# A change to a kernel

A Trainium2 kernel in Tile for eight cores. Each change is traced through the code before it is run; then its result is given, and at the end why.

## The inputs

From the reference program:

~~~python
D_MODEL = 1024
BATCH = 1
SEQ = 1024
DEPTH = 2
D_MIX = 1024
W_GRP = D_MIX // 4
HEAD_DIM = 64
N_HEADS = W_GRP // HEAD_DIM
NSA_DK = 64
CMP_STRIDE = 16
CMP_BLOCK = 2 * CMP_STRIDE
CMP_HIDDEN = 128
SEL_BLOCK = 64
N_SEL = 16
WINDOW = 512
Q_BLOCK = 128
REL_BUCKETS = 32
REL_MAX_EXACT = REL_BUCKETS // 2
REL_MAX_DIST = 128
SGU_CHUNK = 128
CONV_WIDTH = 31
RWKV_LORA = 32
RWKV_GN_EPS = 64e-5
RWKV_SHIFT_W = 3 * W_GRP + 2 * RWKV_LORA
PLE_DIM = 256
NORM_EPS = 1e-6
NEG = -1e30
FORCE = 1e4
PROJ_WIDTHS = [
    W_GRP, NSA_DK, NSA_DK, NSA_DK, NSA_DK, NSA_DK, NSA_DK, 3 * N_HEADS, W_GRP,
    W_GRP, W_GRP, W_GRP,
    W_GRP, W_GRP, W_GRP,
    RWKV_SHIFT_W, W_GRP,
]
N_IN = sum(PROJ_WIDTHS)
kernel_name = "hybrid_nsa_gmlp_conformer_rwkv7_block"
_drawn_inputs = setup_float32
def setup_float32(seed: int = 0) -> dict:
    key = jax.random.key(0)
    ks = iter(jax.random.split(key, 40))
    nrm = lambda shape, s=1.0: s * jax.random.normal(next(ks), shape, jnp.float32)
    D, L, C, H = DEPTH, RWKV_LORA, W_GRP, N_HEADS
    return {
        "x": nrm((BATCH, SEQ, D_MODEL)),
        "p": nrm((DEPTH, BATCH, SEQ, PLE_DIM)),
        "rel_bias": nrm((REL_BUCKETS, N_HEADS), 0.5),
        "w_in": nrm((D, D_MODEL, N_IN), D_MODEL ** -0.5),
        "w_out": nrm((D, D_MIX, D_MODEL), D_MIX ** -0.5),
        "g_pre": 1.0 + nrm((D, D_MODEL), 0.05),
        "g_post": 1.0 + nrm((D, D_MODEL), 0.05),
        "nsa_pos": nrm((D, 2, CMP_BLOCK, NSA_DK), 0.1),
        "nsa_w1": nrm((D, 2, CMP_BLOCK * NSA_DK, CMP_HIDDEN), (CMP_BLOCK * NSA_DK) ** -0.5),
        "nsa_w2": nrm((D, 2, CMP_HIDDEN, NSA_DK), CMP_HIDDEN ** -0.5),
        "sgu_ln_g": 1.0 + nrm((D, C), 0.05),
        "sgu_ln_b": nrm((D, C), 0.02),
        "sgu_w": nrm((D, H, SGU_CHUNK, SGU_CHUNK), SGU_CHUNK ** -0.5),
        "sgu_b": 1.0 + nrm((D, H, SGU_CHUNK), 0.05),
        "conv_w": nrm((D, CONV_WIDTH, C), CONV_WIDTH ** -0.5),
        "conv_b": nrm((D, C), 0.02),
        "conv_ln_g": 1.0 + nrm((D, C), 0.05),
        "conv_ln_b": nrm((D, C), 0.02),
        "conv_pw": nrm((D, C, C), C ** -0.5),
        "conv_pw_b": nrm((D, C), 0.02),
        "rwkv_mu": jax.random.uniform(next(ks), (D, RWKV_SHIFT_W), jnp.float32),
        "rwkv_w0": -2.0 + nrm((D, C), 1.0),
        "rwkv_w_up": nrm((D, L, C), 0.5 * L ** -0.5),
        "rwkv_a0": nrm((D, C), 0.1),
        "rwkv_a_up": nrm((D, L, C), 0.5 * L ** -0.5),
        "rwkv_k_k": 0.85 + nrm((D, C), 0.05),
        "rwkv_k_a": 1.0 + nrm((D, C), 0.05),
        "rwkv_r_k": nrm((D, H, HEAD_DIM), 0.1),
        "rwkv_gn_g": 1.0 + nrm((D, C), 0.05),
        "rwkv_gn_b": nrm((D, C), 0.02),
        "ple_proj": nrm((D, PLE_DIM, D_MODEL), PLE_DIM ** -0.5),
        "ple_gate": nrm((D, D_MODEL, D_MODEL), D_MODEL ** -0.5),
    }
def setup_float32(seed=0):
    import zlib
    import numpy as np
    out = dict(_drawn_inputs(seed))
    spreads = {}
    factors = {'nsa_pos': 3.336,
     'sgu_ln_g': 3.616,
     'sgu_ln_b': 8.0,
     'conv_b': 3.284,
     'conv_ln_b': 6.59,
     'conv_pw_b': 4.051,
     'rwkv_k_k': 3.085,
     'rwkv_gn_b': 4.047}
    for name, (base, spread) in spreads.items():
        noise = np.random.default_rng([zlib.crc32(name.encode()), seed]).standard_normal(out[name].shape)
        drawn = base * np.exp(spread * noise) if base else spread * noise
        out[name] = __import__('jax').numpy.asarray(drawn.astype(out[name].dtype))
    for name, factor in factors.items():
        out[name] = (out[name] * factor).astype(out[name].dtype)
    return out
def setup_inputs():
    return {k: jnp.asarray(v).astype(jnp.bfloat16) for k, v in setup_float32(0).items()}
~~~

## The kernel

This version passes the check below. Parts that the changes do not touch are left out, as marked.

~~~python
import math
import numpy as np
import ml_dtypes
import concourse.bass as bass
import concourse.tile as tile
from concourse import mybir
from concourse.kernels.custom_comms.mesh import tile_mesh_allgather_device
F32 = mybir.dt.float32
BF = mybir.dt.bfloat16
ACT = mybir.ActivationFunctionType
ALU = mybir.AluOpType
AX = mybir.AxisListType
GROUPS = [list(range(8))]
NEG = -1e30
NC = 8
SHIFT = 1040
VL = 2176
E05 = math.exp(-0.5)
GC = math.sqrt(2.0 / math.pi)
def input_shard_spec():
    a = ("core_a", "core_b", "hbm")
    return {"x": (None, a, None), "p": (None, None, a, None)}
def _bucket(n):
    n = np.maximum(n, 0)
    nf = np.maximum(n, 16).astype(np.float32)
    large = 16 + (np.log(nf / np.float32(16)) / np.float32(math.log(8.0)) * np.float32(16)).astype(np.int32)
    large = np.minimum(large, 31)
    return np.where(n < 16, n, large)
# ... lines 29 to 51 left out
def kernel(tc, ins, outs):
# ... lines 53 to 69 left out
    vec_d = nc.dram_tensor("vec_d", [4, VL], BF)
    from contextlib import ExitStack
    with ExitStack() as es:
        cp = es.enter_context(tc.tile_pool(name="cp", bufs=1))
        wp = es.enter_context(tc.tile_pool(name="wp", bufs=1))
        sp = es.enter_context(tc.tile_pool(name="sp", bufs=1))
        pr_ = es.enter_context(tc.tile_pool(name="pr", bufs=3, space=bass.MemoryType.PSUM))
        pa_ = es.enter_context(tc.tile_pool(name="pa", bufs=1, space=bass.MemoryType.PSUM))
        po = es.enter_context(tc.tile_pool(name="po", bufs=1, space=bass.MemoryType.PSUM))
        pb_ = es.enter_context(tc.tile_pool(name="pb", bufs=1, space=bass.MemoryType.PSUM))
        pw_ = es.enter_context(tc.tile_pool(name="pw", bufs=1, space=bass.MemoryType.PSUM))
        def mr_(shape=(128, 512), dt=F32, name="mr"):
            return alloc(pr_, shape, dt, "r", name, 3)
        aflip = [0]
        def mm(shape=(128, 512), dt=F32, name="mm"):
            aflip[0] ^= 1
            return (ma if aflip[0] else mc)(shape, dt, name)
        def ma(shape=(128, 512), dt=F32, name="mm"):
            return alloc(pa_, shape, dt, "a", name, 1)
        def mc(shape=(128, 512), dt=F32, name="mm"):
            return alloc(pa_, shape, dt, "c", name, 1)
        def mo(shape=(128, 512), dt=F32, name="mo"):
            return alloc(po, shape, dt, "po", name, 1)
        wb = [0]
        F2S = []
        def mw(shape=(128, 512), dt=F32, name="mw"):
            wb[0] = 1
            return alloc(pw_, shape, dt, "w", name, 1)
        def mb(shape=(128, 512), dt=F32, name="mb"):
            return alloc(pb_, shape, dt, "b", name, 1)
        ALIAS = {"x1": "every2", "xin": "mix", "tz": "NMQ", "rk": "sq", "DT": "sq", "x1T": "hT", "ysq": "sq", "bon": "lw", "every0": "every2", "mT": "hd", "hal": "kk0", "tc_": "cvt0", "pph": "TT", "zs": "TT", "zm": "NMQ", "swT": "sw", "k1": "Kt"}
        def t_(shape, dt, name):
            return alloc(sp, shape, dt, ALIAS.get(name, name), name, 1)
        HOP = {"PE": 0.18, "DVE": 0.13, "ACT": 0.13, "POOL": 0.13, "SP": 1.0, "CC": 0.3}
# ... lines 104 to 109 left out
        def alloc(pool, shape, dt, tag, name, bufs):
            t = pool.tile(list(shape), dt, tag=tag, name=name) if bufs == 1 else pool.tile(list(shape), dt, tag=tag, bufs=bufs, name=name)
            key = t[:].name
            hist = slots.setdefault(tag, [])
            if len(hist) >= bufs:
                old = hist[-bufs]
                e = max(wr.get(old, (0.0, ""))[0], rd.get(old, 0.0)) + 0.15
                wr[key] = (e, "")
            hist.append(key)
            return t
        def is_ap(x):
            return hasattr(x, "space") and hasattr(x, "name") and hasattr(x, "free_size")
        class Op:
            def __init__(self, eng, name, fn, a, k, pin=True):
                self.t0 = None
                self.eng, self.opname, self.fn, self.a, self.k, self.pin = eng, name, fn, a, k, pin
                aps = [x for x in list(a) + [v for n, v in k.items() if n not in ("accum_out", "out")] if is_ap(x)]
                outs_ = [k[n] for n in ("out", "accum_out") if n in k and is_ap(k[n])]
                if "out" not in k and aps:
                    outs_.append(aps[0])
                    aps = aps[1:]
                self.w, self.r = outs_, aps
                self.wn = [x.name for x in outs_]
                self.rn = [x.name for x in aps]
                self.dur = self.cost()
            def as_(self, t, suffix):
                self.wn = [n + suffix if n == t[:].name else n for n in self.wn]
                return self
# ... lines 138 to 173 left out
            def start(self):
                return max(free[self.eng], self.ready())
# ... lines 176 to 200 left out
            def emit(self):
                r = self.fn(*self.a, **self.k)
                if self.pin:
                    tc.keep_in_program_order(r)
                if self.eng == "POOL":
                    lastpool[0] = r.ins
        class Gather(Op):
            def __init__(self, out_, in_, stream=None):
                self.t0 = None
                self.eng, self.o, self.i, self.stream = "POOL", out_, in_, stream
                self.wn, self.rn = [out_.name], [in_.name]
                self.dur = 0.1
            def commit(self, s):
                free["POOL"] = s + 0.1
                rd[self.i.name] = max(rd.get(self.i.name, 0.0), s + 1.0)
                nb = 2.0
                for d in self.o.shape:
                    nb *= d
                b = max(dmaq[0], s + 0.6)
                dmaq[0] = b + nb / 360e3
                wr[self.o.name] = (dmaq[0] + 1.3, "CC")
            def emit(self):
                with tc.issue_after(lastpool[0]):
                    tile_mesh_allgather_device(tc, self.o, self.i, "R p f -> S p R f", replica_groups=GROUPS, stream=self.stream)
        def gather(o, i, stream=None):
            return Gather(o, i, stream)
        class need:
            def __init__(self, L, f):
                self.L, self.f = L, f
            def ok(self):
                return any(g in self.L.done for g in self.f.split("|"))
        class Pin:
            def __init__(self, eng, name):
                self._e, self._n = eng, name
            def __getattr__(self, n):
                f = getattr(self._e, n)
                return lambda *a, **k: Op(self._n, n, f, a, k)
        V, S, G, T, Q = Pin(nc.vector, "DVE"), Pin(nc.scalar, "ACT"), Pin(nc.gpsimd, "POOL"), Pin(nc.tensor, "PE"), Pin(nc.sync, "SP")
        dma = Q.dma_start
        def rsqrt(out_, in_, n):
            yield G.tensor_tensor(out_, in_, mhalf[:, 0:n], ALU.pow)
        x_sb = sp.tile([128, 1024], F32, name="x_sb")
        xin = t_([128, 1024], BF, "xin")
        CB = cp.tile([128, cb.shape[1]], BF, name="CB")
        CBa = cp.tile([128, 384], BF, name="CBa")
        smalls = [cp.tile([12, 128], BF, name=f"small{i}") for i in range(2)]
        tapsm = [cp.tile([64, 128], BF, name=f"tapsm{i}") for i in range(2)]
        IDb = CBa[:, 0:128]
        ANTI = CBa[:, 128:256]
        M_LT, M_LE = CB[:, 0:128], CB[:, 128:256]
        LEV = [CB[:, 640 + 128 * j: 768 + 128 * j] for j in range(7)]
        LEVT = [CB[:, 512:640]]
        rb = cp.tile([33, 4], BF, name="rb")
        ones = cp.tile([128, 128], BF, name="ones")
        mhalf = cp.tile([128, 8], F32, name="mhalf")
        every1 = cp.tile([128, 16, 514], BF, name="every1")
        Sall = cp.tile([128, 8, 2, 64], BF, name="Sall")
        cat = cp.tile([65, 128], BF, name="cat")
        pay = cp.tile([128, 514], BF, name="pay")
        pay2 = cp.tile([128, 384], BF, name="pay2")
        S0 = cp.tile([128, 2, 128], BF, name="S0")
        hid = cp.tile([128, 2, 64], BF, name="hid")
        vc = cp.tile([64, 65], BF, name="vc")
        kcT = cp.tile([97, 64], BF, name="kcT")
        qS = cp.tile([97, 4, 128], BF, name="qS")
        qW = cp.tile([97, 4, 128], BF, name="qW")
        wkS = cp.tile([97, 8, 128], BF, name="wkS")
        wkW = cp.tile([97, 5, 128], BF, name="wkW")
        zE = cp.tile([128, 7, 128], BF, name="zE")
        everyZ = cp.tile([128, 9, 7], BF, name="everyZ")
        zl = cp.tile([128, 7], BF, name="zl")
        halfid = cp.tile([128, 64], BF, name="halfid")
        SM = [cp.tile([128, 12], F32, name=f"sm{i}") for i in range(2)]
        SMB = [cp.tile([128, 64], BF, name=f"smb{i}") for i in range(2)]
        CF = cp.tile([128, cf.shape[1]], F32, name="CF")
        C_EX, C_IN, C_SU, W2 = CF[:, 0:128], CF[:, 128:256], CF[:, 256:384], CF[:, 384:386]
        WMK = CB[:, 1536:1664]
        SHM = CBa[:, 256:384]
        hkR = cp.tile([128, 4, 2, 128], BF, name="hkR")
        hkc_ = cp.tile([64, 4, 128], BF, name="hkc")
        oh_s = wp.tile([33, VL], BF, tag="Wg", name="oh_s")
        vec_s = wp.tile([4, VL], BF, tag="Wp", name="vec_s")
        ROWSA = [("rwkv_mu", 832), ("rwkv_k_k", 256), ("rwkv_k_a", 256)]
        ROWSB = [("rwkv_r_k", 256), ("rwkv_gn_g", 256), ("rwkv_gn_b", 256), ("sgu_ln_g", 256), ("sgu_ln_b", 256),
                 ("conv_ln_g", 256), ("conv_ln_b", 256), ("g_post", 1024)]
        PIECES = (("WR", 0, 2444, 3276), ("WA", 0, 0, 908), ("Wo", 512, 3276, 3532), ("Wo", 0, 1676, 2188),
# ... lines 287 to 289 left out
        LY = [Layer(), Layer()]
# ... lines 291 to 294 left out
        def walloc(L, i, t):
            w = {"WR": 832, "WA": 908, "Wo": 1024, "Wg": 1024}[t]
            if t == "WR":
                big = alloc(wp, [128, 6656], BF, "WR", f"WR{i}", 1)
                L.wt[t] = big[:, 0:8 * 832].rearrange("p (k c) -> p k c", k=8)
            else:
                L.wt[t] = alloc(wp, [128, 8, w], BF, t, f"{t}w{i}", 1)[:]
        def loadw(i, n, step=1):
            L = LY[i]
            t, o, a, b = PIECES[n]
            wsrc = ins["w_in"][i].rearrange("(k p) n -> p k n", p=128)
            for k0 in range(0, 8, step):
                yield dma(L.wt[t][:, k0:k0 + step, o:o + b - a], wsrc[:, k0:k0 + step, a:b])
        def loadrows(i, spec, tag):
            L = LY[i]
            tot = sum(w for _, w in spec)
            rows = alloc(wp, [128, tot], BF, tag, f"{tag}{i}", 1)
            c0 = 0
            for nm, w in spec:
                L.P[nm] = rows[:, c0:c0 + w]
                c0 += w
                a = ins[nm][i]
                src = a.rearrange("a b -> (a b)") if len(a.shape) == 2 else a
                yield dma(L.P[nm], src.unsqueeze(0).to_broadcast([128, src.shape[0]]))
        def load_lora(i):
            lo = alloc(wp, [65, 512], BF, "lora", f"lora{i}", 1)
            yield G.memset(lo[:], 0.0)
            yield dma(lo[0:32, 0:256], ins["rwkv_w_up"][i, :, :])
            yield dma(lo[32:64, 256:512], ins["rwkv_a_up"][i, :, :])
            yield dma(lo[64:65, 0:256], ins["rwkv_w0"][i, :].unsqueeze(0))
            yield dma(lo[64:65, 256:512], ins["rwkv_a0"][i, :].unsqueeze(0))
            LY[i].lo = lo
        def load_w1(i):
            L = LY[i]
            L.w1 = alloc(wp, [128, 32, 128], BF, "w1", f"w1_{i}", 1)
            for a in range(2):
                for q in range(0, 32, 8):
                    yield dma(L.w1[64 * a:64 * a + 64, q:q + 8, :], ins["nsa_w1"][i, a].rearrange("(q d) n -> d q n", d=64)[:, q:q + 8, :])
            L.w2t = cp.tile([128, 2, 64], BF, name=f"w2_{i}")
            yield dma(L.w2t[:], ins["nsa_w2"][i].rearrange("a p d -> p a d"))
            L.pos = t_([64, 64], BF, "pos")
            yield dma(L.pos[:], ins["nsa_pos"][i].rearrange("a q d -> (a q) d"))
        def load_misc(i):
            L = LY[i]
# ... lines 339 to 351 left out
        def load_out(i, which):
            L = LY[i]
            tag, nm = (("Wo", "w_out"), ("Wg", "ple_gate"))[which]
            t = alloc(wp, [128, 8, 1024], BF, tag, f"{nm}{i}", 1)
            for k in range(8):
                yield dma(t[:, k, :], ins[nm][i].rearrange("(k p) n -> p k n", p=128)[:, k, :])
            if which:
                L.Wgt = t
            else:
                L.Wout = t
        def Wc(L, k, c0, c1):
            for (t, o, a, b) in PIECES:
                if a <= c0 and c1 <= b:
                    return L.wt[t][:, k, c0 - a + o:c1 - a + o]
            raise ValueError(c0)
        def proj(L, c0, w, lhs, p_, col=0):
            for k in range(8):
                yield T.matmul(p_[:, col:col + w], lhs(k), Wc(L, k, c0, c0 + w), start=k == 0, stop=k == 7)
            return p_
        def mkgate(L, j, src):
            tt = t_([128, 256], F32, f"gtmp{int(j > 0)}")
            yield S.activation(tt[:], src, ACT.Tanh, scale=0.5)
            yield V.scalar_tensor_tensor(L.gate[:, j, :], tt[:], 1.0, src, ALU.add, ALU.mult)
        def Rgen(i):
            L = LY[i]
            P = L.P
# ... lines 378 to 380 left out
            for n in range(2):
                yield S.activation(mr_()[:], x_sb[:, 512 * n:512 * n + 512], ACT.Square, scale=1.0 / 32, accum_out=ss[:, n:n + 1])
            ms = t_([128, 1], F32, "ms")
            rs = t_([128, 1], F32, "rs")
# ... lines 385 to 393 left out
            for n in range(2):
# ... lines 395 to 397 left out
                else:
                    yield S.activation(h[:, cs], x_sb[:, cs], ACT.Copy, scale=rs[:])
            for n in range(2):
                pt = mr_((128, 4, 128), BF)
# ... lines 402 to 405 left out
                else:
                    for k in range(4, 8):
                        yield S.activation(hT[:, k, 32:160], pt[:, k - 4, :], ACT.Copy, scale=SM[i][:, k:k + 1])
            L.done.add("hT0")
            hal = t_([128, 8, 32], BF, "hal")
            yield V.tensor_copy(hal[:], hT[:, :, 128:160])
            yield gather(every0[:, 1:9].rearrange("p r k t -> p r (k t)"), hal[:].rearrange("p k t -> p (k t)"))
            yield need(LY[0], "ms")
            L.gate = t_([128, 4, 256], BF, "gate")
            L.mix = t_([128, 1024], BF, "mix")
            L.done.add("hT")
            L.done.add("ex0")
            own = lambda k: hT[:, k, 32:160]
            yield need(L, "ld_WR")
            yield need(L, "ld_rowsA")
            zA, zB = mr_(), mr_()
            yield from proj(L, 2444 + 768, 64, own, zA, 0)
            yield from proj(L, 2444 + 256, 512, own, zB, 0)
            yield from proj(L, 2444, 256, own, zA, 64)
            zs = t_([128, 832], BF, "zs")
            zm = t_([128, 832], BF, "zm")
# ... lines 427 to 463 left out
            for b in (0, 1):
                yield T.matmul(xr[:, 128 * b:128 * b + 128], zE[:, b, :], IDb, start=False, stop=b == 1, skip_group_check=True)
            yield S.activation(cat[0:32, :], plor[0:32, :], ACT.Tanh)
            yield S.copy(cat[32:64, :], plor[32:64, :])
            r_, k_, v_ = xs[:, 0:256], xs[:, 256:512], xs[:, 512:768]
# ... lines 469 to 472 left out
            tz = t_([128, 512], F32, "tz")
            yield S.activation(tz[:, 0:256], pl[:, 0:256], ACT.Tanh, scale=0.5)
            yield S.activation(tz[:, 256:512], pl[:, 256:512], ACT.Tanh, scale=0.5)
            sq = t_([128, 256], F32, "sq")
            yield S.activation(sq[:], kk0[:], ACT.Square)
            yield S.copy(xs[:, 256:768], xk[:])
            yield S.copy(xs[:, 0:256], xr[:, 0:256])
# ... lines 480 to 503 left out
            exn = t_([128, 256], BF, "exn")
            yield S.activation(exn[:], pe[:, 256:512], ACT.Exp, scale=-1.0)
            kk = t_([128, 4, 64], BF, "kk")
            yield V.tensor_tensor(kk[:], kk0[:].rearrange("p (h d) -> p h d", h=4), rn[:].unsqueeze(2).to_broadcast([128, 4, 64]), ALU.mult)
# ... lines 508 to 518 left out
            TT = t_([128, 2, 4, 128], BF, "TT")
# ... lines 520 to 525 left out
            XX, LT = [], []
# ... lines 527 to 550 left out
            NMQ = t_([128, 4, 3, 128], BF, "NMQ")
            MV = t_([128, 4, 64], BF, "MV")
# ... lines 553 to 556 left out
            DT = t_([128, 2, 128], F32, "DT")
            def nmq(hh):
                j, s = hh // 2, hh % 2
                sl = slice(64 * s, 64 * s + 64)
                p_ = mr_((128, 3, 128))
                yield T.matmul(p_[:, 0, :], TT[sl, j, 2, :], TT[sl, j, 1, :], start=True, stop=True)
                yield T.matmul(p_[:, 1:3, :], TT[sl, j, 3, :], TT[sl, j, 0:2, :], start=True, stop=True)
                yield V.tensor_tensor(NMQ[:, hh].rearrange("p a b -> p (a b)"), p_[:].rearrange("p a b -> p (a b)"), CB[:, 128:512], ALU.mult)
# ... lines 565 to 625 left out
            GH = t_([128, 2, 2, 2, 64], BF, "GH")
# ... lines 627 to 677 left out
            ysq = t_([128, 256], F32, "ysq")
            yield S.activation(ysq[:], py[:].rearrange("p h d -> p (h d)"), ACT.Square)
            ve = t_([128, 4], F32, "gve")
            yield V.tensor_reduce(ve[:], ysq[:].rearrange("p (h d) -> p h d", h=4), AX.X, ALU.add)
# ... lines 682 to 698 left out
            for n in range(2):
                cs = slice(512 * n, 512 * n + 512)
                yield S.activation(junk[:, cs], os_[n][:], ACT.Square, scale=1.0 / 32, accum_out=s2[:, n:n + 1])
                if n == 1:
                    yield V.scalar_tensor_tensor(ms[:], s2[:, 0:1], 1e-6, s2[:, 1:2], ALU.add, ALU.add)
# ... lines 704 to 729 left out
            for n in range(2):
                cs = slice(512 * n, 512 * n + 512)
                p_ = pgs[n]
                yield S.activation(th[:, cs], p_[:], ACT.Tanh, scale=0.5)
                yield V.tensor_tensor(th[:, cs], th[:, cs], L.pph[:, cs], ALU.mult)
                if i == 0:
# ... lines 736 to 744 left out
        def bonus(i):
            L = LY[i]
# ... lines 747 to 760 left out
            yield G.tensor_tensor(bon[:], bon[:], P["rwkv_gn_b"], ALU.add)
            yield G.tensor_tensor(bon[:], bon[:], L.gate[:, 3, :], ALU.mult)
            L.gg = t_([128, 256], BF, "gg")
            yield G.tensor_tensor(L.gg[:], P["rwkv_gn_g"], L.gate[:, 3, :], ALU.mult)
            L.done.add("bon")
        def lnorm(L, dst, src, gk, bk, eps, nm):
            st = t_([128, 6], F32, nm + "st")
            yield V.bn_stats(st[:], src)
            ag = t_([128, 2], F32, nm + "ag")
            yield V.bn_aggr(ag[:], st[:])
            ve = t_([128, 1], F32, nm + "ve")
            yield V.tensor_scalar(ve[:], ag[:, 1:2], eps, None, ALU.add)
            rv = t_([128, 1], F32, nm + "rv")
            yield from rsqrt(rv[:], ve[:], 1)
            t0 = t_([128, 256], BF, nm + "t0")
            yield V.tensor_scalar(t0[:], src, ag[:, 0:1], rv[:], ALU.subtract, ALU.mult)
            yield V.tensor_tensor(t0[:], t0[:], L.P[gk], ALU.mult)
            yield V.tensor_tensor(dst, t0[:], L.P[bk], ALU.add)
        def F1gen(i):
            L = LY[i]
            P = L.P
            yield need(L, "hT")
            hT = L.hT
            own = lambda k: hT[:, k, 32:160]
            yield need(L, "ld_WA")
            WA = L.wt["WA"]
            pk = mm((128, 384))
            for (c0, w, col) in ((256, 128, 0), (384, 64, 128), (512, 64, 256)):
                for k in range(8):
                    yield T.matmul(pk[0:w, col:col + 128], WA[:, k, c0:c0 + w], own(k), start=k == 0, stop=k == 7)
            yield S.copy(pay[:, 0:128], pk[:, 0:128])
            yield S.copy(pay[0:64, 128:384], pk[0:64, 128:384])
            pv = yield from proj(L, 448, 460, own, mm())
            yield S.copy(pay[:, 384:448], pv[:, 0:64])
            yield S.copy(pay[:, 449:513], pv[:, 128:192])
            yield gather(every1[:, 7:15, :], pay[:], stream="kv")
            L.done.add("kv")
            thg = t_([128, 12], F32, "thg")
            yield S.activation(thg[:], pv[:, 192:204], ACT.Tanh, scale=0.5)
            gts = t_([128, 4, 3], F32, "gts")
            yield from mkgate(L, 0, pv[:, 204:460])
            yield V.tensor_scalar(gts[:].rearrange("p h b -> p (h b)"), thg[:], 1.0, 0.5, ALU.add, ALU.mult)
            pq = mm((64, 4, 128))
            for hh in range(4):
                for k in range(8):
                    yield T.matmul(pq[:, hh, :], WA[:, k, 64 * hh:64 * hh + 64], own(k), start=k == 0, stop=k == 7)
            yield S.mul(qS[0:64], pq[:], 0.125)
            yield V.tensor_copy(qW[0:64], qS[0:64])
# ... lines 809 to 814 left out
            def neg_rows(mx, q):
                nm = t_([128, 4], BF, "nm" + sfx)
                yield V.tensor_scalar(nm[:], mx, -1e29, -1.0, ALU.max, ALU.mult)
                pr = mk((97, 4, 128))
                for hh in range(4):
                    yield T.matmul(pr[96:97, hh, :], nm[:, hh:hh + 1], IDb, start=True, stop=True)
                yield S.copy(q[96:97].rearrange("p a b -> p (a b)"), pr[96:97].rearrange("p a b -> p (a b)"))
            def finish(po_, br, dst):
                den = t_([128, 4], F32, "den" + sfx)
                yield V.tensor_scalar(den[:], po_[:, :, 64], 1e-30, None, ALU.max)
                yield V.reciprocal(den[:], den[:])
                yield V.tensor_tensor(den[:], den[:], gts[:, :, br], ALU.mult)
                yield V.tensor_tensor(dst, po_[:, :, 0:64], den[:].unsqueeze(2).to_broadcast([128, 4, 64]), ALU.mult)
            def hk(hs, j):
                a = hkR[:, hs, j, :]
                return a.rearrange("p a b -> p (a b)") if hs.stop - hs.start == 1 else a
# ... lines 831 to 847 left out
                def pv_(pT, m):
                    for hh in range(4):
                        yield T.matmul(pob[:, hh, :], pT[:, hh, :], vchunk(m), start=(m == 0 and hh == 0),
                                 stop=(m == nch - 1 and hh == 3), skip_group_check=True)
# ... lines 852 to 865 left out
                yield from pv_(*prev)
                if hook is not None:
                    yield from hook()
                yield from finish(pob, br, dst)
            return neg_rows, finish, smax, sexp
        def SELgen(i):
            L = LY[i]
            yield need(L, "F1a")
            neg_rows, finish, smax, sexp = attn_tools(L, ma, "s")
            yield V.tensor_copy(wkS[0:64], every1[0:64, bass.ds(pid, 8), 128:256])
            wvS = t_([128, 8, 65], BF, "wvS")
            yield G.tensor_copy(wvS[:], every1[:, bass.ds(pid, 8), 384:449])
            yield need(LY[0], "hk0")
            mx8 = t_([128, 4, 2], F32, "mx8")
            mx = t_([128, 4], F32, "mx")
            yield from smax(qS, wkS, 8, [((hh,), half, 4 * half, 4 * half + 4) for hh in range(4) for half in range(2)], mx8)
            yield V.tensor_reduce(mx[:], mx8[:], AX.X, ALU.max)
            yield from neg_rows(mx[:], qS)
            L.ys = t_([128, 4, 64], F32, "yt")
            yield from sexp(1, qS, wkS, lambda m: wvS[:, m, :], 8, mo((128, 4, 65)), L.ys[:], [ma])
            L.done.add("sel")
        def CWgen(i):
            L = LY[i]
            yield need(L, "F1a")
            neg_rows, finish, smax, sexp = attn_tools(L, mc, "c")
            yield need(L, "ld_w1")
            pos = L.pos
            pt = mc((128, 64), BF)
            yield T.transpose(pt[0:64, 0:64], pos[:, :], CBa[0:64, 0:64])
            yield S.copy(every1[0:64, 15, 0:32], pt[0:64, 0:32])
            pt2 = mc((128, 64))
            yield T.matmul(pt2[64:128, 0:32], pos[:, :], CBa[0:64, 32:64], start=True, stop=True)
            yield S.copy(every1[64:128, 15, 0:32], pt2[64:128, 0:32])
            hz = t_([128, 2, 64], F32, "hz")
            hth = t_([128, 2, 64], F32, "hth")
            posb = t_([128, 2], F32, "posb")
            w1, w2t = L.w1, L.w2t
            for a in range(2):
                sl = slice(64 * a, 64 * a + 64)
                ph = mc((128, 2, 72))
                kv = every1[sl, 7:16, 0:128].rearrange("p r (n q) -> p r n q", q=16)
                for part in range(2):
                    for q in range(16):
                        yield T.matmul(ph[:, part], w1[sl, 16 * part + q, :], kv[:, :, :, q], start=q == 0, stop=q == 15)
                yield V.tensor_copy(posb[:, a:a + 1], ph[:, 0, 64:65])
                yield V.tensor_tensor(posb[:, a:a + 1], posb[:, a:a + 1], ph[:, 1, 65:66], ALU.add)
                yield V.tensor_scalar(hz[:, a, 0:63], ph[:, 0, 0:63], posb[:, a:a + 1], None, ALU.add)
                yield V.tensor_tensor(hz[:, a, 0:63], hz[:, a, 0:63], ph[:, 1, 1:64], ALU.add)
                yield S.activation(hth[:, a, 0:63], hz[:, a, 0:63], ACT.Tanh, scale=0.5)
                yield V.scalar_tensor_tensor(hid[:, a, 0:63], hth[:, a, 0:63], 1.0, hz[:, a, 0:63], ALU.add, ALU.mult)
            yield S.copy(wkW[0:64], every1[0:64, 3:16][:, bass.ds(pid, 5), 256:384])
            wv = t_([128, 5, 65], BF, "wv")
            yield G.tensor_copy(wv[:], every1[:, 3:16][:, bass.ds(pid, 5), 449:514])
            pkc = mc((128, 128))
            yield T.matmul(pkc[0:64, 0:64], w2t[:, 0, :], hid[:, 0, :], start=True, stop=True)
            yield T.matmul(pkc[0:64, 64:128], hid[:, 1, :], w2t[:, 1, :], start=True, stop=True)
            yield S.mul(kcT[0:64, :], pkc[0:64, 0:64], 0.5)
            yield S.mul(vc[:, 0:64], pkc[0:64, 64:128], 0.5)
            L.done.add("hid")
            yield need(LY[0], "hk0")
            J64 = CBa[0:64, 192:256]
            hkc = hkc_
            pm = mc((128, 4, 64))
            for hh in range(4):
                yield T.matmul(pm[:, hh, :], qS[0:64, hh, :], kcT[0:64, :], start=True, stop=False)
                yield T.matmul(pm[:, hh, :], hkc[:, hh, :], J64, start=False, stop=True)
            mxc = t_([128, 4], F32, "mxc")
            yield V.tensor_reduce(mxc[:], pm[:], AX.X, ALU.max)
            yield from neg_rows(mxc[:], qW)
            pc = mc((128, 512))
            yield T.matmul(pc[0:64, :], J64, hkc[:].rearrange("p h t -> p (h t)"), start=True, stop=False)
            yield T.matmul(pc[0:64, :], kcT[:], qW[:].rearrange("p h t -> p (h t)"), start=False, stop=True)
            ptc = t_([64, 4, 128], BF, "ptc")
            yield S.activation(ptc[:].rearrange("p h t -> p (h t)"), pc[0:64, :], ACT.Exp)
            poc = mc((128, 4, 65))
            for hh in range(4):
                yield T.matmul(poc[:, hh, :], ptc[:, hh, :], vc[:], start=True, stop=True)
            ya = t_([128, 4, 64], F32, "ya")
            yw = t_([128, 4, 64], F32, "yw")
            yield from finish(poc, 0, ya[:])
            mxw = t_([128, 4, 2], F32, "mxw")
            mx = t_([128, 4], F32, "mxc")
            spw = [((hh,), 0, 1, 5) for hh in range(4)] + [((0, 1, 2, 3), 1, 0, 1)]
            yield from smax(qW, wkW, 5, spw, mxw)
            yield V.tensor_reduce(mx[:], mxw[:], AX.X, ALU.max)
            yield from neg_rows(mx[:], qW)
            fl = lambda t: t[:].rearrange("p h d -> p (h d)")
            def hook():
                if "sel" in L.done:
                    yield V.tensor_tensor(ya[:], ya[:], L.ys[:], ALU.add)
                    yield V.tensor_tensor(fl(ya), fl(ya), L.gate[:, 0, :], ALU.mult)
                    L.done.add("yag")
            yield need(L, "pyd")
            yield from sexp(2, qW, wkW, lambda m: wv[:, m, :], 5, mc((128, 4, 65)), yw[:], [mr_], hook)
            g0 = L.gate[:, 0, :]
            if "yag" in L.done:
                yield V.tensor_tensor(fl(yw), fl(yw), g0, ALU.mult)
                yield V.tensor_tensor(L.mix[:, 0:256], fl(yw), fl(ya), ALU.add)
            else:
                yield V.tensor_tensor(ya[:], ya[:], yw[:], ALU.add)
                yield need(L, "sel")
                yield V.tensor_tensor(ya[:], ya[:], L.ys[:], ALU.add)
                yield V.tensor_tensor(L.mix[:, 0:256], fl(ya), g0, ALU.mult)
            L.done.add("F1")
        def F2gen(i):
            L = LY[i]
            P = L.P
            yield need(L, "hT")
            hT = L.hT
            own = lambda k: hT[:, k, 32:160]
            yield need(L, "ld_Wo")
            pzd = yield from proj(L, 3276, 256, own, mb())
            yield from mkgate(L, 3, pzd[:, 0:256])
            L.done.add("zd")
            yield need(L, "halo")
            xc = t_([128, 2, 160], BF, "xc")
            for c in range(2):
                gl = mb((128, 2, 160))
                for n in range(2):
                    c0 = 1676 + 256 * n + 128 * c
                    for k in range(8):
                        yield T.matmul(gl[:, n, :], Wc(L, k, c0, c0 + 128), hT[:, k, :], start=k == 0, stop=k == 7)
                tt = t_([128, 160], F32, "ctmp")
                yield S.activation(tt[:], gl[:, 1, :], ACT.Tanh, scale=0.5)
                yield V.scalar_tensor_tensor(xc[:, c, :], tt[:], 1.0, gl[:, 0, :], ALU.add, ALU.mult)
            L.done.add("lo0")
            xc2 = t_([128, 2, 2, 160], BF, "xc2")
            yield V.memset(xc2[64:128, :, :, 159:160], 0.0)
            yield V.tensor_copy(xc2[0:64, :, 0, :], xc[0:64, :, :])
            yield V.tensor_copy(xc2[64:128, :, 1, 0:159], xc[64:128, :, 1:160])
            yield S.copy(xc2[64:128, :, 0, 0:159], xc[0:64, :, 1:160])
            yield S.copy(xc2[0:64, :, 1, :], xc[64:128, :, :])
            yield need(L, "dg")
            yield need(L, "ld_misc")
            dg = L.dg
            pcv = mb((128, 256))
            for c in range(2):
                cs = slice(128 * c, 128 * c + 128)
                yield T.matmul(pcv[:, cs], ones[0:1, :], P["conv_b"][:, cs], start=True, stop=False, skip_group_check=True)
                for g in (2 * c, 2 * c + 1):
                    for pair in range(16):
                        yield T.matmul(pcv[:, 64 * g:64 * g + 64], xc2[:, c, g % 2, 2 + 2 * pair:130 + 2 * pair], dg[:, g, pair, :],
                                       start=False, stop=pair == 15 and g % 2 == 1, skip_group_check=True)
            L.done.add("dgfree")
            yc = t_([128, 256], BF, "yc")
            yield from lnorm(L, yc[:], pcv[:, 0:256], "conv_ln_g", "conv_ln_b", 1e-5, "cv")
            L.done.add("pcv")
            F2S[1] = 0.0
            tc_ = t_([128, 256], BF, "tc_")
            yield S.activation(tc_[:], yc[:], ACT.Tanh, scale=0.5)
            yield V.scalar_tensor_tensor(yc[:], tc_[:], 1.0, yc[:], ALU.add, ALU.mult)
            yield need(L, "F2b")
            pt = mw((128, 2, 128), BF)
            for c in range(2):
                yield T.transpose(pt[:, c, :], yc[:, 128 * c:128 * c + 128], IDb)
            ycT = t_([128, 2, 128], BF, "ycT")
            yield S.mul(ycT[:], pt[:], 0.5)
            pw = mw((128, 256))
            yield T.matmul(pw[:], ones[0:1, :], P["conv_pw_b"], start=True, stop=False)
            for c in range(2):
                yield T.matmul(pw[:], ycT[:, c, :], L.cpw[:, c, :], start=False, stop=c == 1)
            yield need(L, "g2")
            yield V.tensor_tensor(L.mix[:, 512:768], pw[:], L.gate[:, 2, :], ALU.mult)
            wb[0] = 0
            L.done.add("F2")
            if i == 0:
                yield need(L, "ld_sm1")
                yield from smprep(1, mw)
                yield from tapprep(1, mw)
                L.done.add("sm1")
            F2S[1] = 0.3
            pt = mw((128, 2, 128), BF)
            for k in range(2):
                yield T.transpose(pt[:, k, :], L.pin[:, 128 * k:128 * k + 128], IDb)
            pT_ = t_([128, 2, 128], BF, "pT_")
            yield S.copy(pT_[:].rearrange("p a b -> p (a b)"), pt[:].rearrange("p a b -> p (a b)"))
            wb[0] = 0
            yield need(L, "F3")
            L.pph = t_([128, 1024], BF, "pph")
            for n in range(2):
                q_ = (ma, mc)[n]()
                for k in range(2):
                    yield T.matmul(q_[:], pT_[:, k, :], L.Wp[:, k, 512 * n:512 * n + 512], start=k == 0, stop=k == 1)
                yield S.mul(L.pph[:, 512 * n:512 * n + 512], q_[:], 0.5)
            L.done.add("pph")
        def F2bgen(i):
            L = LY[i]
            P = L.P
            yield need(L, "hT")
            yield need(L, "zd")
            hT = L.hT
            own = lambda k: hT[:, k, 32:160]
            yield need(L, "ld_misc")
            pt = mw((128, 4, 128), BF)
            for hh in range(4):
                yield T.transpose(pt[:, hh, :], L.sw[:, hh, :], IDb)
            swT = t_([128, 4, 128], BF, "swT")
            yield V.tensor_tensor(swT[:], pt[:], M_LE.unsqueeze(1).to_broadcast([128, 4, 128]), ALU.mult)
            wb[0] = 0
            yield need(L, "ld_Wg")
            pz = mw()
            yield from proj(L, 908, 256, own, pz, 0)
            yield from proj(L, 1164, 256, own, pz, 256)
            uvs = t_([128, 1024], F32, "tg")
            uvr, sqv = uvs[:, 0:512], uvs[:, 512:1024]
            yield S.activation(sqv, pz[:], ACT.Square)
            yield S.copy(uvr, pz[:])
            wb[0] = 0
            pg_ = mw()
            yield from proj(L, 1420, 256, own, pg_, 0)
            yield V.tensor_scalar(sqv, sqv, 0.044715, 1.0, ALU.mult, ALU.add)
            yield G.tensor_tensor(sqv, sqv, uvr, ALU.mult)
            yield from proj(L, 2188, 256, own, pg_, 256)
            yield S.activation(sqv, sqv, ACT.Tanh, scale=GC)
            uv = t_([128, 512], BF, "uv")
            yield V.scalar_tensor_tensor(uv[:], sqv, 1.0, uvr, ALU.add, ALU.mult)
            vn = t_([128, 256], BF, "vn")
            yield from lnorm(L, vn[:], uv[:, 256:512], "sgu_ln_g", "sgu_ln_b", 4e-5, "sg")
            yield from mkgate(L, 1, pg_[:, 0:256])
            yield from mkgate(L, 2, pg_[:, 256:512])
            wb[0] = 0
            L.done.add("g2")
            L.done.add("lo1")
            uvg = t_([128, 256], BF, "yb")
            yield G.tensor_tensor(uvg[:], uv[:, 0:256], L.gate[:, 1, :], ALU.mult)
            psv = mw((128, 256))
            for hh in range(4):
                yield T.matmul(psv[:, 64 * hh:64 * hh + 64], swT[:, hh, :], vn[:, 64 * hh:64 * hh + 64], start=True, stop=True)
            for hh in range(4):
                hs = slice(64 * hh, 64 * hh + 64)
                yield V.scalar_tensor_tensor(L.mix[:, 256 + 64 * hh:320 + 64 * hh], psv[:, hs], SM[i][:, 8 + hh:9 + hh], uvg[:, hs], ALU.add, ALU.mult)
            wb[0] = 0
            L.done.add("F2b")
        def F3gen(i):
            L = LY[i]
            yield need(L, "pcv")
            yield need(L, "F2b")
            yield need(L, "sel")
            yield need(L, "ld_out")
            L.os_ = [mo(), mb()]
            L.mT = t_([128, 8, 128], BF, "mT")
            rem = [("F2b", 2), ("mix", 6), ("F2", 4), ("F1", 0)]
            cnt = [0]
            def pick():
                return next((r for r in rem if r[0] in L.done), None)
            def trans(k0):
                pt = ma((128, 2, 128), BF)
                for n in range(2):
                    yield T.transpose(pt[:, n, :], L.mix[:, 128 * (k0 + n):128 * (k0 + n) + 128], IDb)
                yield S.mul(L.mT[:, k0:k0 + 2, :], pt[:], 0.25 if k0 == 2 else 0.5)
            def outp(k0):
                c = cnt[0]
                cnt[0] += 1
                for n in range(2):
                    for k in (k0, k0 + 1):
                        yield T.matmul(L.os_[n][:], L.mT[:, k, :], L.Wout[:, k, 512 * n:512 * n + 512], start=c == 0 and k == k0, stop=c == 3 and k > k0)
            prev = None
            while rem:
                r = pick()
                if r is None:
                    if prev is not None:
                        yield from outp(prev)
                        prev = None
                        if pick() is not None:
                            continue
                    yield need(L, "|".join(x[0] for x in rem))
                    r = pick()
                rem.remove(r)
                yield from trans(r[1])
                if prev is not None:
                    yield from outp(prev)
                prev = r[1]
            yield from outp(prev)
            L.done.add("F3")
        LY0 = LY[0]
        def smprep(i, mk=mb):
            pt = mk((128, 128), BF)
            yield T.transpose(pt[:, 0:12], smalls[i][:, :], CBa[0:12, 0:12])
            yield V.tensor_copy(SM[i][:], pt[:, 0:12])
        def tapprep(i, mk=mb):
            pt = mk((128, 128), BF)
            yield T.transpose(pt[:, 0:64], tapsm[i][:, :], CBa[0:64, 0:64])
            yield V.tensor_copy(SMB[i][:], pt[:, 0:64])
        def Pgen():
            for i in range(2):
                yield V.memset(tapsm[i][:], 0.0)
            yield V.memset(rb[:], NEG)
            LY0.done.add("rbms")
            yield V.memset(ones[:], 1.0)
            yield V.memset(mhalf[:], -0.5)
            yield V.tensor_copy(x_sb[:, 0:512], xin[:, 0:512])
            yield V.tensor_copy(x_sb[:, 512:1024], xin[:, 512:1024])
            LY0.done.add("x")
            yield from smprep(0)
            LY0.done.add("sm")
            yield V.tensor_tensor(halfid[:], IDb[:, 0:64], IDb[:, 64:128], ALU.add)
            yield V.tensor_scalar(halfid[:], halfid[:], 0.5, None, ALU.mult)
            yield need(LY0, "hT")
            for c0 in range(0, VL, 512):
                w = min(512, VL - c0)
                p_ = mb()
                yield T.matmul(p_[0:4, 0:w], rb[:, :], oh_s[:, c0:c0 + w], start=True, stop=True)
                yield S.copy(vec_s[:, c0:c0 + w], p_[0:4, 0:w])
            LY0.done.add("vec")
            yield from tapprep(0)
            LY0.done.add("smt")
        def PGgen():
            yield need(LY0, "rms")
            yield G.memset(zl[:], 0.0)
            yield G.memset(everyZ[:, 0, :], 0.0)
            yield V.memset(zE[:], 0.0)
            yield G.memset(cat[64:65, :], 1.0)
            yield G.memset(pay[:, 384:514], 1.0)
            yield G.memset(pay[64:128, 128:384], 0.0)
            yield need(LY0, "hT0")
            yield V.memset(every1[:, 0:7, :], 0.0)
            yield V.memset(every1[:, 15, :], 0.0)
            for t in (qS, qW):
                yield G.memset(t[64:96], 0.0)
            for t in (wkS, wkW):
                yield V.memset(t[64:96], 0.0)
            LY0.done.add("msq")
            yield G.memset(kcT[64:96], 0.0)
            yield G.memset(kcT[96:97, :], 1.0)
            for t in (wkS, wkW):
                yield V.memset(t[96:97], 1.0)
            yield G.memset(pay2[:], 0.0)
            yield G.memset(Sall[:, 0], 0.0)
            yield G.memset(S0[:], 0.0)
            yield G.memset(hid[:], 0.0)
            yield G.memset(vc[:], 1.0)
            LY0.done.add("ms")
        def DGgen(i):
            L = LY[i]
            if i == 0:
                yield need(L, "ms")
                yield need(L, "smt")
            else:
                yield need(LY0, "F2")
                yield need(LY0, "sm1")
            L.dg = alloc(wp, [128, 4, 16, 64], BF, "dg", "dg", 1)
            dg = L.dg
            for g in range(4):
                for t0 in range(0, 16, 4):
                    yield G.tensor_tensor(dg[:, g, t0:t0 + 4], halfid[:].unsqueeze(1).to_broadcast([128, 4, 64]),
                                          SMB[i][:, 16 * g + t0:4 + 16 * g + t0].unsqueeze(2).to_broadcast([128, 4, 64]), ALU.mult)
            L.done.add("dg")
        def Dgen():
            A, B = LY[0], LY[1]
            def smalls_(i):
                small = smalls[i]
                yield dma(small[0:8, :], ins["g_pre"][i, :].rearrange("(k p) -> k p", p=128))
                yield dma(small[8:12, :], ins["sgu_b"][i, :, :])
            def taps_(i):
                small = tapsm[i]
                for g in range(4):
                    w64 = ins["conv_w"][i, :, 64 * g:64 * g + 64]
                    yield dma(small[16 * g:15 + 16 * g, :].rearrange("p (a c) -> p a c", a=2), w64[0:30, :].rearrange("(p a) c -> p a c", a=2))
                    yield dma(small[15 + 16 * g:16 + 16 * g, 0:64], w64[30:31, :])
            def weave(big, small, n=1):
                small = list(small)
                for b in big:
                    yield b
                    for _ in range(n):
                        if small:
                            yield small.pop(0)
                yield from small
            for n in range(2):
                yield dma(xin[:, 512 * n:512 * n + 512], ins["x"][0, :, 512 * n:512 * n + 512])
            yield dma(CBa[:], cba_d[:, :])
            walloc(A, 0, "WR")
            yield need(A, "rbms")
            rbl = [dma(rb[0:32, :], ins["rel_bias"][:, :]), dma(oh_s[:], oh_d[:, :])]
            yield from weave(loadw(0, 0, 2), list(smalls_(0)) + list(loadrows(0, ROWSA, "rowsA")), 2)
            A.done.add("ld_WR")
            A.done.add("ld_rowsA")
            walloc(A, 0, "WA")
            yield from weave(loadw(0, 1, 2), rbl + list(load_lora(0)) + [dma(CF[:], cf_d[:, :])] + list(taps_(0)), 2)
            A.done.add("ld_WA")
            yield need(A, "zE")
            yield dma(CB[:], cb_d[:, :])
            yield need(A, "msq")
            def augs():
                for t in (qS, qW):
                    yield dma(t[65:66].rearrange("p a b -> p (a b)"), aug_d[9:10, 0:512])
                for t, n in ((wkS, 0), (wkW, 3)):
                    f = t[:].rearrange("p a b -> p (a b)")
                    yield dma(f[64:65], aug_d[8:9, 128 * n:])
                    yield dma(f[65:66], aug_d[bass.ds(pid, 1), 128 * n:])
            yield from weave(load_w1(0), augs())
            A.done.add("ld_w1")
            yield need(A, "vec")
            walloc(A, 0, "Wo")
            def vecs():
                yield dma(vec_d[:, :], vec_s[:])
                yield dma(hkR[:].rearrange("p h j t -> p h (j t)"), bass.AP(vec_d, SHIFT - 127, [[1, 128], [VL, 4], [1, 256]]))
                yield dma(hkc_[:], bass.AP(vec_d, pid * 128 + (SHIFT - 1039), [[16, 64], [VL, 4], [1, 128]]))
                for t in (qS, qW):
                    yield dma(t[64:65], bass.AP(vec_d, SHIFT + 512, [[1, 1], [VL, 4], [1, 128]]))
            yield from weave(loadw(0, 2, 2), vecs(), 2)
            A.done.add("hk0")
            yield from loadw(0, 3, 2)
            A.done.add("ld_Wo")
            walloc(A, 0, "Wg")
            yield from loadw(0, 4, 2)
            yield from loadw(0, 5, 2)
            A.done.add("ld_Wg")
            yield from load_misc(0)
            A.done.add("ld_misc")
            yield from smalls_(1)
            yield from taps_(1)
            A.done.add("ld_sm1")
            yield need(A, "WAfree")
            walloc(B, 1, "WA")
            yield from loadw(1, 1)
            B.done.add("ld_WA")
            yield need(A, "L")
            yield from load_lora(1)
            yield from loadrows(1, ROWSA, "rowsA")
            B.done.add("ld_rowsA")
            yield need(A, "lo0")
# ... lines 1287 to 1317 left out
        def chain(*gs):
            for g in gs:
                yield from g
        def SELall():
            for i in range(2):
                yield from SELgen(i)
        def CWall():
            for i in range(2):
                yield from CWgen(i)
        def F1all():
            for i in range(2):
                yield need(LY[i], "hT")
                yield from F1gen(i)
        def F2all():
            for i in range(2):
                yield need(LY[i], "hT")
                yield from F2gen(i)
        def F2ball():
            for i in range(2):
                yield from F2bgen(i)
        def Rall():
            for i in range(2):
                yield from Rgen(i)
# ... lines 1341 to 1346 left out
        def fetch(n):
            try:
                pend[n] = next(streams[n][0])
            except StopIteration:
                alive[n], pend[n] = False, None
        hist = []
        def warm(g, st_):
            if wb[0]:
                return
            while hist and hist[0][0] < st_ - 3.4:
# ... lines 1357 to 1365 left out
        AGE = 0.15
# ... lines 1367 to 1395 left out
~~~

## The check

Each version is built for the chip and then run in the instruction-level simulator with its race detector on. The run must end, and the outputs must be finite and agree with the reference within bounds. A version can fail by a data race, a semaphore race, a deadlock, NaN or inf, wrong values, a read of memory that it has not written, or a refusal by the build. The simulator fills memory that was never written with NaN and refuses most reads of bytes that still belong to an earlier tile. Tile gives a tile its slot at its first write; tiles of one tag take their slots in the order in which the code first writes them, while other ready work may be reordered; a deadlock over slots is found when the kernel is built.

## Change 1, to the kernel above

~~~diff
--- before.py
+++ after.py
@@ -1063,27 +1063,27 @@
             yield V.tensor_tensor(swT[:], pt[:], M_LE.unsqueeze(1).to_broadcast([128, 4, 128]), ALU.mult)
             wb[0] = 0
             yield need(L, "ld_Wg")
+            pg_ = mw()
+            yield from proj(L, 1420, 256, own, pg_, 0)
+            yield from proj(L, 2188, 256, own, pg_, 256)
+            gt = t_([128, 512], F32, "gtmp2")
+            yield S.activation(gt[:], pg_[:], ACT.Tanh, scale=0.5)
+            yield V.scalar_tensor_tensor(L.gate[:, 1:3, :].rearrange("p a b -> p (a b)"), gt[:], 1.0, pg_[:], ALU.add, ALU.mult)
+            wb[0] = 0
             pz = mw()
             yield from proj(L, 908, 256, own, pz, 0)
             yield from proj(L, 1164, 256, own, pz, 256)
             uvs = t_([128, 1024], F32, "tg")
             uvr, sqv = uvs[:, 0:512], uvs[:, 512:1024]
-            yield S.activation(sqv, pz[:], ACT.Square)
+            yield S.activation(sqv, pz[:], ACT.Square, scale=math.sqrt(0.044715))
             yield S.copy(uvr, pz[:])
             wb[0] = 0
-            pg_ = mw()
-            yield from proj(L, 1420, 256, own, pg_, 0)
-            yield V.tensor_scalar(sqv, sqv, 0.044715, 1.0, ALU.mult, ALU.add)
-            yield G.tensor_tensor(sqv, sqv, uvr, ALU.mult)
-            yield from proj(L, 2188, 256, own, pg_, 256)
+            yield V.scalar_tensor_tensor(sqv, sqv, 1.0, uvr, ALU.add, ALU.mult)
             yield S.activation(sqv, sqv, ACT.Tanh, scale=GC)
             uv = t_([128, 512], BF, "uv")
             yield V.scalar_tensor_tensor(uv[:], sqv, 1.0, uvr, ALU.add, ALU.mult)
             vn = t_([128, 256], BF, "vn")
             yield from lnorm(L, vn[:], uv[:, 256:512], "sgu_ln_g", "sgu_ln_b", 4e-5, "sg")
-            yield from mkgate(L, 1, pg_[:, 0:256])
-            yield from mkgate(L, 2, pg_[:, 256:512])
-            wb[0] = 0
             L.done.add("g2")
             L.done.add("lo1")
             uvg = t_([128, 256], BF, "yb")
~~~

### Trace

1. Hunks in order.
 (a) The `pg_ = mw()` block moves ahead of `pz = mw()`. Its two projections now run back to back into columns 0:256 and 256:512 of PSUM tag "w".
 (b) A new SBUF tile `gt`, [128, 512] F32, tag "gtmp2", replaces two `mkgate` calls. One Tanh and one `scalar_tensor_tensor` write `L.gate[:, 1:3, :]`.
 (c) `Square` gains `scale=math.sqrt(0.044715)`.
 (d) The DVE `tensor_scalar` and POOL `tensor_tensor` on `sqv` become one DVE `scalar_tensor_tensor`.
 (e) The late `mkgate` pair and its `wb[0] = 0` disappear.

2. Tag "w" has one slot. First writes formerly went pt, pz, pg_, psv; now they go pt, pg_, pz, psv. Could a later tile be traced before the earlier one's last reader? `pt` is last read by the `swT` multiply. `pg_` is last read by the new `scalar_tensor_tensor`, yielded before `pz = mw()`. `pz` is last read by `S.copy(uvr, pz[:])`, and `psv` comes several yields later. Each release depends only on earlier-traced instructions of the same generator, so pinned order gives no slot cycle. F2gen's own `mw` calls stand behind `need(L, "F2b")`, set after psv's readers.

3. Are weights present before the earlier projections? `yield need(L, "ld_Wg")` still precedes both blocks. For layer 0, pieces 4 and 5 are both loaded before `A.done.add("ld_Wg")`. The layer-1 load is partly left out, but the same flag stood ahead of all four projections, and Tile orders the reads behind the DMAs.

4. Accumulation in `pg_`: k runs 0, 1, ..., 7 into columns 0:256, start at k=0 and stop at k=7. Then k=0 starts on 256:512. The Trainium skill's PSUM page says `first_mm` clears bits over the whole bank but not data. The first group is complete by then, so its sums remain. `pz` repeats the pattern. One bank is 512 fp32, exactly the tile.

5. Gate operands. ACT reads PSUM [128, 512] F32 into `gt` F32. DVE then takes `gt` from SBUF and `pg_` from PSUM: one PSUM input, which is allowed. It depends on `gt`, so the two engines' reads of that bank cannot coincide. The output is rows 1 and 2 of a [128, 4, 256] BF tile; those rows are adjacent and flatten to 512. Column mapping: 1420 lands at 0:256 for gate 1, 2188 at 256:512 for gate 2, as `mkgate` had it. Value: (tanh(z/2)+1)·z, unchanged.

6. Gate readers: does anyone read an old layer's bytes? `L.gate` is assigned before `L.done.add("hT")`, which F2bgen awaits. `uvg` reads gate 1 later in the same generator; F2gen reads gate 2 after `need(L, "g2")`, still set after the write. The write only moved earlier. The layer-1 tile shares a one-slot tag and cannot take it until layer 0's accessors finish.

7. GELU arithmetic. Square of (√0.044715·x) is 0.044715x². Then (sqv + 1.0)·uvr gives x + 0.044715x³, and Tanh uses `scale=GC`. Formerly (0.044715x²+1)·x: equal apart from rounding. At x=2: 0.17886, then 2.35772 both ways. The DVE form updates `sqv` in place at identical elements; `uvr` occupies the other half of `uvs`, so nothing overlaps partially.

8. The waits of the removed POOL step go with it. `sqv` comes from ACT's Square and `uvr` from ACT's copy; DVE now waits on both through Tile, then ACT's Tanh waits on DVE. `lastpool` merely points at an earlier POOL instruction, harmless for `issue_after`.

9. `wb[0]`: after `pz` is drained it becomes 0 until `psv = mw()`, a longer interval than before. `warm` is partly left out. A zero interval while no "w" tile is live already occurred between `pg_` and `psv`, and also before `need(L, "ld_Wg")`; here `pz` has been read by both consumers when the flag drops. No live accumulation is exposed.

10. Space: "gtmp2" adds 512 × 4 = 2048 bytes per partition, while "gtmp1" stays for gate 3 in F2gen. Several pool tiles and constant widths are left out, so the total cannot be formed. This remains the unresolved risk. PSUM gains no tag.

11. Weighing: no order, value or operand fault follows from the printed lines. The riskiest new access is the merged write to `L.gate[:, 1:3, :]`, closed by the adjacency of its rows and by "g2" following it. The forecast is a pass, with a small chance of a refusal over the extra 2 KiB.

Verdict before the run: it passes the check (chance of passing: 87 in 100).

### Result

The version passed the check.

## Why change 1 passed

A near version was refused by the build:

~~~text
ValueError: I-1474: Engine Pool is invalid for TensorScalarPtr instruction. Must be DVE. A scalar_tensor_tensor runs only on the Vector engine (DVE), and the compiler refuses the program. Use nc.vector.scalar_tensor_tensor
~~~

From that version to this one:

~~~diff
--- before.py
+++ after.py
@@ -1079,5 +1079,5 @@
             yield S.copy(uvr, pz[:])
             wb[0] = 0
-            yield G.scalar_tensor_tensor(sqv, sqv, 1.0, uvr, ALU.add, ALU.mult)
+            yield V.scalar_tensor_tensor(sqv, sqv, 1.0, uvr, ALU.add, ALU.mult)
             yield S.activation(sqv, sqv, ACT.Tanh, scale=GC)
             uv = t_([128, 512], BF, "uv")
~~~

The change fuses a DVE `tensor_scalar` and a Pool `tensor_tensor` into one `scalar_tensor_tensor`, so the surviving line must sit on an engine that has that instruction. The line that keeps it right is `yield V.scalar_tensor_tensor(sqv, sqv, 1.0, uvr, ALU.add, ALU.mult)`.

The near version differs in one letter, `G.` for `V.`, and the build refused it: "Engine Pool is invalid for TensorScalarPtr instruction. Must be DVE." The deciding rule comes from that message. The removed Pool operation was a plain `tensor_tensor`, which the passing kernel already ran there, so its engine could not simply be kept for the fused form. Both tensor operands, `sqv` and `uvr`, are SBUF halves of `uvs`.

The values hold as well: `Square` with `scale=math.sqrt(0.044715)` gives 0.044715x², and (that + 1.0)·x is the former product up to rounding. The earlier `pg_` is drained by the merged gate write before `pz = mw()`, so the single "w" slot passes on in order. The merged write fills adjacent gate rows 1 and 2, and `L.done.add("g2")` still follows it.

On a chip. No chip run of this version is shown, and a pass in the simulator leaves that open.

The trace in hindsight. The forecast was right. Step 7 settles the arithmetic and step 2 the slot order. On the fused operation, step 7 calls it "The DVE form" and step 8 follows its waits, but neither says that the instruction exists only on DVE, the point on which the near version failed; step 5 checks operands for the gate write only. Step 7's example recounts: 0.044715·4 = 0.17886, and 1.17886·2 = 2.35772. Step 10's 512 × 4 = 2048 bytes is right; its doubt about space is settled by the build going through. Step 9 rested partly on `warm`, and steps 3 and 10 on left-out loads and widths.

To carry over. When two elementwise operations on different engines are fused into one `scalar_tensor_tensor`, check that the fused instruction is issued on the Vector engine, since the build refuses it on Pool.
